# A change to a kernel

A Trainium2 kernel in Tile for eight cores. Each change is traced through the code before it is run; then its result is given, and at the end why.

## The inputs

From the reference program:

~~~python
D_MODEL = 1024
BATCH = 1
SEQ = 512
DEPTH = 1
GRID_W = 64
CTX_LEN = 256
CONV_W = 1024
CONV_K = 3
N_HEADS = 16
HEAD_DIM = 64
ATTN_W = N_HEADS * HEAD_DIM
WIN_ROWS_MAX = 8
WIN_COLS = 16
ROPE_BASE = 10000.0
EPS = 1e-6
N_BRANCH = 2
IN_SIZES = [CONV_W] * 4 + [ATTN_W] * 4 + [D_MODEL] * N_BRANCH
IN_COLS = sum(IN_SIZES)
K_OFF = 4 * CONV_W + ATTN_W
V_END = 4 * CONV_W + 3 * ATTN_W
kernel_name = "hybrid_gated_conv_neighbourhood_attn_block"
_drawn_inputs = setup_float32
def setup_float32(seed: int = 0) -> dict:
    key = jax.random.key(0)
    ks = jax.random.split(key, 16)
    f32 = jnp.float32
    nrm = lambda k, shape, s: jax.random.normal(k, shape, f32) * s
    return {
        "x": nrm(ks[0], (BATCH, SEQ, D_MODEL), 1.0),
        "c": nrm(ks[1], (BATCH, D_MODEL), 1.0),
        "ctx": nrm(ks[2], (BATCH, CTX_LEN, D_MODEL), 1.0),
        "c_ctx": nrm(ks[3], (D_MODEL,), 1.0),
        "w_mod": nrm(ks[4], (DEPTH, D_MODEL, 3 * D_MODEL), D_MODEL ** -0.5),
        "b_mod": nrm(ks[5], (DEPTH, 3 * D_MODEL), 0.02),
        "pre_g": 1.0 + nrm(ks[6], (DEPTH, D_MODEL), 0.05),
        "post_g": 1.0 + nrm(ks[7], (DEPTH, D_MODEL), 0.05),
        "w_in": nrm(ks[8], (DEPTH, D_MODEL, IN_COLS), D_MODEL ** -0.5),
        "conv_w": nrm(ks[9], (DEPTH, CONV_K, CONV_W), CONV_K ** -0.5),
        "conv_b": nrm(ks[10], (DEPTH, CONV_W), 0.02),
        "rpb": nrm(ks[11], (DEPTH, N_HEADS, 2 * WIN_ROWS_MAX - 1, 2 * WIN_COLS - 1), 0.1),
        "w_out_conv": nrm(ks[12], (DEPTH, CONV_W, D_MODEL), CONV_W ** -0.5),
        "w_out_attn": nrm(ks[13], (DEPTH, ATTN_W, D_MODEL), ATTN_W ** -0.5),
        "w_o": nrm(ks[14], (DEPTH, D_MODEL, D_MODEL), D_MODEL ** -0.5),
    }
def setup_float32(seed=0):
    import zlib
    import numpy as np
    out = dict(_drawn_inputs(seed))
    spreads = {}
    factors = {'conv_b': 8.0, 'rpb': 8.0}
    for name, (base, spread) in spreads.items():
        noise = np.random.default_rng([zlib.crc32(name.encode()), seed]).standard_normal(out[name].shape)
        drawn = base * np.exp(spread * noise) if base else spread * noise
        out[name] = __import__('jax').numpy.asarray(drawn.astype(out[name].dtype))
    for name, factor in factors.items():
        out[name] = (out[name] * factor).astype(out[name].dtype)
    return out
def setup_inputs():
    return {k: jnp.asarray(v).astype(jnp.bfloat16) for k, v in setup_float32(0).items()}
~~~

## The kernel

This version passes the check below.

~~~python
import numpy as np
import concourse.bass as bass
from concourse import mybir
from concourse.libnrt import PhysicalAddress, get_dma_mask_from_physical, logical_to_physical_core_id
from concourse.kernels.custom_comms.operand import DstId, remote_transfer
AL = ("core_a", "core_b", "hbm")
BF = mybir.dt.bfloat16
F32 = mybir.dt.float32
ACTF = mybir.ActivationFunctionType
ALU = mybir.AluOpType
AX = mybir.AxisListType
NEG = -1.0e30
def input_shard_spec():
    return {
        "w_mod": (None, None, AL),
        "b_mod": (None, AL),
        "conv_w": (None, None, AL),
        "conv_b": (None, AL),
        "rpb": (None, AL, None, None),
    }
def _const_tables():
    import ml_dtypes
    ident = np.eye(128, dtype=np.float32)
    rot = np.zeros((128, 128), np.float32)
    for h in range(2):
        for q in range(2):
            o = h * 64 + q * 32
            for i in range(16):
                rot[o + 16 + i, o + i] = -1.0
                rot[o + i, o + 16 + i] = 1.0
    gg, rr, jj = np.meshgrid(np.arange(8), np.arange(8), np.arange(8), indexing="ij")
    t = (rr * 64 + gg * 8 + jj).reshape(-1)
    inv = 10000.0 ** (-np.arange(0, 32, 2, dtype=np.float32) / 32)
    ar = (t // 64).astype(np.float32)[:, None] * inv
    ac = (t % 64).astype(np.float32)[:, None] * inv
    ang = np.concatenate([ar, ar, ac, ac], axis=-1).T
    ang = np.concatenate([ang, ang], axis=0)
    sel = np.zeros((8, 16, 2, 8, 8), np.float32)
    for r in range(8):
        for m in range(16):
            sel[r, 15 - m, m // 8, r, m % 8] = 1.0
    cs = np.concatenate([ident, rot, sel.reshape(128, 128)], axis=1)
    trig = np.concatenate([np.cos(ang), np.sin(ang)], axis=1)
    mask = np.full((2, 8, 8, 3, 32), NEG, np.float32)
    for ty, i in enumerate((0, 1, 3)):
        for m in range(16):
            c = 16 * i + m
            s = min(max(c - 8, 0), 48)
            for x in range(32):
                kc = 16 * i - 8 + x
                if 0 <= kc < 64 and s <= kc < s + 16:
                    mask[m // 8, :, m % 8, ty, x] = 0.0
    mask = mask.reshape(128, 96)
    pair = np.zeros((128, 128), np.float32)
    for i in range(128):
        pair[i, i % 32 :: 32] = 1.0
    b = ml_dtypes.bfloat16
    return cs.astype(b), trig.astype(b), mask.astype(b), pair
def kernel(tc, ins, outs):
    nc = tc.nc
    out = outs[0]
    G = [list(range(8))]
    cs_np, trig_np, mask_np, pair_np = _const_tables()
    cs_d = nc.inline_tensor(cs_np, name="c_cs")
    trig_d = nc.inline_tensor(trig_np, name="c_trig")
    mask_d = nc.inline_tensor(mask_np, name="c_mask")
    pair_d = nc.inline_tensor(pair_np, name="c_pair")
    mm = nc.tensor.matmul
    from contextlib import ExitStack
    with ExitStack() as es:
        P = es.enter_context(tc.sbuf_pool(name="persist", bufs=1))
        W = es.enter_context(tc.sbuf_pool(name="work", bufs=2))
        PS = es.enter_context(tc.psum_pool(name="ps", bufs=2))
        ET = mybir.EngineType
        es.enter_context(tc.manual_schedule(engines={ET.PE, ET.Activation, ET.DVE, ET.Pool, ET.SP}))
        def acc():
            return PS.tile([128, 512], F32, name="acc", tag="acc", bufs=2)
        def sbank(shape=(128, 512), dt=F32):
            return PS.tile(list(shape), dt, name="s", tag="s", bufs=4)
        mod = P.tile([128, 8, 6], F32, name="mod")
        uar = P.tile([128, 8, 64], BF, name="uar")
        gr = P.tile([128, 8, 2, 64], BF, name="gr")
        ubr = P.tile([128, 8, 64], BF, name="ubr")
        fin = P.tile([128, 2, 8, 256], BF, name="fin")
        cc = es.enter_context(tc.collective(replica_groups=G, shared_outs=[mod[:], uar[:], gr[:], ubr[:], fin[:]], sems=6))
        sems = list(cc.sems)
        def exchange(dst, src, **pattern):
            r0 = sems.pop(0)
            inc = cc.remote_dma_broadcast_einops(dst, src, remote_sem=r0, **pattern)
            cc.wait_inc(r0, inc, acquire=[dst])
        SYNC = mybir.DependencyInfo(mybir.DependencyClass.Sync, mybir.DependencyReason.DATA)
        NOSYNC = mybir.DependencyInfo(mybir.DependencyClass.NoSync, mybir.DependencyReason.DATA)
        packa = P.tile([16, 128], BF, name="packa")
        packc = P.tile([4, 128], BF, name="packc")
        pack = P.tile([11, 128], BF, name="pack")
        cs = P.tile([128, 384], BF, name="cs")
        ident, rot, sel = cs[:, 0:128], cs[:, 128:256], cs[:, 256:384]
        xs = P.tile([128, 6, 1024], BF, name="xs")
        xg = ins["x"][0].rearrange("(r t j) c -> t r j c", r=8, t=4)
        cr = ins["ctx"][0].rearrange("(t p) c -> t p c", p=128)
        wm = P.tile([128, 8, 384], BF, name="wm")
        wmr = ins["w_mod"][0].rearrange("(k p) c -> p k c", p=128)
        def load_x(t):
            nc.sync.dma_start(out=xs[:, t, :], in_=xg[t])
        wv = ins["w_in"][0].rearrange("(k p) (j c) -> p k j c", p=128, j=10)
        wt = {}
        late_loads = []
        def load_w(j, ks=(0, 8)):
            if j not in wt:
                wt[j] = P.tile([128, 8, 128], BF, name=f"w{j}")
            return nc.sync.dma_start(out=wt[j][:, ks[0] : ks[1], :], in_=wv[:, ks[0] : ks[1], j, bass.ds(pid * 128, 128)])
        eps = P.tile([128, 1], F32, name="eps")
        nc.vector.memset(eps[:], 1e-6)
        act0 = P.tile([128, 1], F32, name="act0")
        nc.scalar.activation(act0[:], eps[:], ACTF.Tanh)
        nc.scalar.dma_start(out=packa[0:8, :], in_=ins["c"][0, :].rearrange("(k p) -> k p", p=128))
        nc.scalar.dma_start(out=packa[8:16, :], in_=ins["c_ctx"][:].rearrange("(k p) -> k p", p=128))
        nc.scalar.dma_start(out=pack[8:11, :], in_=ins["b_mod"][0, :].rearrange("(k p) -> k p", p=128))
        nc.scalar.dma_start(out=pack[0:8, :], in_=ins["pre_g"][0, :].rearrange("(k p) -> k p", p=128))
        nc.gpsimd.dma_start(out=cs[:], in_=cs_d[:])
        load_x(0)
        load_x(1)
        nc.sync.dma_start(out=wm[:, 0:4, :], in_=wmr[:, 0:4, :])
        nc.sync.dma_start(out=wm[:, 4:8, :], in_=wmr[:, 4:8, :])
        load_x(2)
        load_x(3)
        pid = nc.sync.partition_id()
        load_w(5, (0, 4))
        late_loads.append(load_w(5, (4, 8)))
        load_w(4)
        T = P.tile([16, 30, 32], BF, name="T")
        nc.vector.memset(T[:], 0.0)
        wz = P.tile([128, 512], BF, name="wz")
        nc.vector.memset(wz[:], 0.0)
        r_ = ins["rpb"][0]
        src = bass.AP(tensor=r_.tensor, offset=0, ap=[[1, 8], [31, 30], [1, 24]])
        nc.gpsimd.dma_start(out=T[0:8, :, 8:32], in_=src)
        nc.gpsimd.dma_start(out=T[8:16, :, 0:24], in_=src)
        nc.gpsimd.dma_start(out=packc[0:3, :], in_=ins["conv_w"][0])
        nc.gpsimd.dma_start(out=packc[3:4, :], in_=ins["conv_b"][:])
        mask = P.tile([128, 3, 32], BF, name="mask")
        nc.gpsimd.dma_start(out=mask[:], in_=mask_d[:].rearrange("p (a c) -> p a c", a=3))
        trig = P.tile([128, 2, 512], BF, name="trig")
        cosT, sinT = trig[:, 0, :], trig[:, 1, :]
        nc.sync.dma_start(out=xs[:, 4, :], in_=cr[0])
        load_w(6)
        nc.sync.dma_start(out=xs[:, 5, :], in_=cr[1])
        nc.sync.dma_start(out=trig[:], in_=trig_d[:].rearrange("p (a b) -> p a b", a=2))
        pg = P.tile([128, 256], BF, name="pg")
        pgs = ins["post_g"][0]
        nc.sync.dma_start(out=pg[:], in_=bass.AP(tensor=pgs.tensor, offset=0, ap=[[256, 4], [0, 32], [1, 256]]))
        for j in (7, 1, 2, 3, 0):
            load_w(j)
        wg = P.tile([128, 8, 256], BF, name="wg")
        gv = ins["w_in"][0].rearrange("(k p) c -> p k c", p=128)
        nc.sync.dma_start(out=wg[:], in_=gv[:, :, bass.ds(pid * 256 + 8192, 256)])
        pair = P.tile([128, 128], F32, name="pair")
        nc.sync.dma_start(out=pair[:], in_=pair_d[:])
        wo, big = {}, []
        for nm in ("w_out_conv", "w_out_attn", "w_o"):
            wo[nm] = P.tile([128, 8, 1024], BF, name=nm)
            src = ins[nm][0].rearrange("(k p) c -> p k c", p=128)
            for q in range(4):
                d_ = nc.sync.dma_start(out=wo[nm][:, 2 * q : 2 * q + 2, :], in_=src[:, 2 * q : 2 * q + 2, :])
                if len(big) >= 3:
                    tc.add_manual_dep(d_.ins, big[-3].ins.name, SYNC, reason="keep the queues short for the exchanges")
                big.append(d_)
        xo = P.tile([128, 2, 256], BF, name="xo")
        for ph in range(2):
            nc.sync.dma_start(out=xo[:, ph, :], in_=ins["x"][0, bass.ds(pid * 64 + 32 * ph, 32), :].rearrange("t (q c) -> q t c", q=4))
        mhalf = P.tile([128, 8], F32, name="mhalf")
        nc.vector.memset(mhalf[:], -0.5)
        def after(op, *prev):
            for p_ in prev:
                tc.add_manual_dep(op.ins, p_.ins.name, NOSYNC, reason="order")
        wps = acc()
        def warm(n):
            for _ in range(n):
                mm(wps[:], wz[:, 0:128], wz[:], start=True, stop=True)
        hT = P.tile([128, 8, 768], BF, name="hT")
        junk = P.tile([128, 1024], BF, name="junk")
        junk2 = P.tile([128, 1024], BF, name="junk2")
        def square(dst, t, eng):
            if eng == "a":
                nc.scalar.activation(junk[:], xs[:, t, :], ACTF.Square, scale=1.0 / 32.0, accum_out=dst)
            else:
                nc.vector.scalar_tensor_tensor(junk2[:], xs[:, t, :], 1.0 / 1024.0, xs[:, t, :], op0=ALU.mult, op1=ALU.mult, accum_out=dst)
        def rstd(ssq, n=2, other=None):
            se = W.tile([128, n], F32, name="se", bufs=4)
            if other is None:
                nc.vector.tensor_scalar(se[:], ssq, 1e-6, None, op0=ALU.add)
            else:
                nc.vector.scalar_tensor_tensor(se[:], ssq, 1e-6, other, op0=ALU.add, op1=ALU.add)
            rs = W.tile([128, n], F32, name="rs", bufs=4)
            nc.gpsimd.tensor_tensor(rs[:], se[:], mhalf[:, 0:n], op=ALU.pow)
            return rs
        def normed(t, rs):
            xn = W.tile([128, 1024], BF, name="xn", bufs=4)
            nc.vector.tensor_scalar(xn[:], xs[:, t, :], rs, None, op0=ALU.mult)
            return xn
        warm(7)
        pk_ps = PS.tile([128, 32], BF, name="pk_ps", tag="o", bufs=1)
        nc.tensor.transpose(pk_ps[:, 0:16], packa[:], ident[0:16, 0:16])
        cola = P.tile([128, 16], F32, name="cola")
        nc.vector.tensor_copy(cola[:], pk_ps[:, 0:16])
        nc.gpsimd.memset(fin[:], 0.0)
        ssq0 = W.tile([128, 2], F32, name="ssq", bufs=3)
        ssq1 = W.tile([128, 1], F32, name="ssq1")
        square(ssq0[:, 0:1], 0, "a")
        square(ssq0[:, 1:2], 1, "v")
        tc0 = W.tile([128, 16], F32, name="tc0")
        nc.scalar.activation(tc0[:], cola[:], ACTF.Tanh, scale=0.5)
        square(ssq1[:, 0:1], 2, "a")
        ssq3 = W.tile([128, 2], F32, name="ssq", bufs=3)
        nc.scalar.activation(junk[:, 0:512], xs[:, 3, 0:512], ACTF.Square, scale=1.0 / 32.0, accum_out=ssq3[:, 0:1])
        silu2 = P.tile([128, 16], BF, name="silu2")
        nc.vector.scalar_tensor_tensor(silu2[:], tc0[:], 1.0, cola[:], op0=ALU.add, op1=ALU.mult)
        rs0 = rstd(ssq0[:])
        warm(7)
        pb_ps = PS.tile([128, 16], BF, name="pb_ps", tag="o", bufs=1)
        nc.tensor.transpose(pb_ps[:, 0:11], pack[:], ident[0:11, 0:11])
        cols = P.tile([128, 11], F32, name="cols")
        nc.vector.tensor_copy(cols[:], pb_ps[:, 0:11])
        xt_ps = [sbank((128, 2, 512), BF) for i in range(4)]
        def x_tr(t, xn):
            for k in range(8):
                dst = xt_ps[k // 2][:, k % 2, 128 * t : 128 * t + 128].rearrange("p (g r j) -> p r g j", g=2, r=8)
                nc.tensor.transpose(dst, xn[:, 128 * k : 128 * k + 128], ident)
        xn0, xn1 = normed(0, rs0[:, 0:1]), normed(1, rs0[:, 1:2])
        rs2 = rstd(ssq1[:], 1)
        sl = silu2[:].rearrange("p (t k) -> p k t", t=2)
        mod_ps = PS.tile([128, 3, 2], F32, name="mod_ps", tag="o", bufs=1)
        for j in range(3):
            for k in range(8):
                mod_mm = mm(mod_ps[:, j, :], wm[:, k, 128 * j : 128 * j + 128], sl[:, k, :], start=(k == 0), stop=(k == 7))
        x_tr(0, xn0)
        x_tr(1, xn1)
        modl = P.tile([128, 3, 2], F32, name="modl")
        dm = nc.vector.scalar_tensor_tensor(modl[:], mod_ps[:], 0.5, cols[:, 8:11].unsqueeze(2).to_broadcast([128, 3, 2]), op0=ALU.mult, op1=ALU.add)
        nc.vector.scalar_tensor_tensor(junk2[:, 0:512], xs[:, 3, 512:1024], 1.0 / 1024.0, xs[:, 3, 512:1024], op0=ALU.mult, op1=ALU.mult, accum_out=ssq3[:, 1:2])
        for d in late_loads:
            tc.add_manual_dep(d.ins, dm.ins.name, SYNC, reason="keep the queues short for the exchange")
        exchange(mod[:], modl[:].rearrange("p a b -> p (a b)"), repeat="R p f -> S p R f")
        modv = mod[:].rearrange("p r (j t) -> p (r j) t", t=2)
        rs3 = rstd(ssq3[:, 0:1], 1, ssq3[:, 1:2])
        xn2 = normed(2, rs2[:])
        xn3 = normed(3, rs3[:])
        warm(2)
        x_tr(2, xn2)
        x_tr(3, xn3)
        Tb = P.tile([128, 2, 8, 32], BF, name="Tb")
        Tv = T[:].rearrange("p (h d) x -> p h d x", h=2)
        for r in range(8):
            nc.gpsimd.dma_start(out=Tb[16 * r : 16 * r + 16], in_=Tv[:, :, 7 - r : 15 - r, :])
        sfac = P.tile([128, 2, 8], F32, name="sfac")
        for t in range(2):
            nc.vector.scalar_tensor_tensor(sfac[:, t, :], modv[:, 8:16, t], 1.0, cols[:, 0:8], op0=ALU.add, op1=ALU.mult)
        def modulate(a, b, t, srcs, plan):
            for k, e in plan:
                if e == "a":
                    nc.scalar.activation(hT[:, k, a:b], srcs[k], ACTF.Identity, scale=sfac[:, t, k : k + 1], bias=modv[:, k, t : t + 1])
                else:
                    nc.vector.tensor_scalar(hT[:, k, a:b], srcs[k], sfac[:, t, k : k + 1], modv[:, k, t : t + 1], op0=ALU.mult, op1=ALU.add)
        K_ORDER = (0, 2, 1, 4, 3, 5, 6, 7)
        modulate(0, 512, 0, [xt_ps[k // 2][:, k % 2, :] for k in range(8)], [(k, "a" if k in (2, 3, 6) else "v") for k in K_ORDER])
        gtb = P.tile([128, 8], BF, name="gtb")
        nc.vector.tensor_copy(gtb[:], modv[:, 16:24, 0])
        pc_ps = PS.tile([128, 8], BF, name="pc_ps", tag="o", bufs=1)
        nc.tensor.transpose(pc_ps[:, 0:4], packc[:], ident[0:4, 0:4])
        cwh = P.tile([128, 4], F32, name="cwh")
        nc.vector.tensor_scalar(cwh[:], pc_ps[:, 0:4], 0.5, None, op0=ALU.mult)
        def proj(j, a=None, ks=range(8)):
            a = a or acc()
            for k in ks:
                mm(a[:], wt[j][:, k, :], hT[:, k, 0:512], start=(k == 0), stop=(k == 7))
            return a
        kT = P.tile([128, 512], BF, name="kT")
        qT = P.tile([128, 512], BF, name="qT")
        ka, qa = acc(), acc()
        LAG = 4
        for n in range(8 + LAG):
            for a, j, m in ((ka, 5, n), (qa, 4, n - LAG)):
                if 0 <= m < 8:
                    mm(a[:], wt[j][:, K_ORDER[m], :], hT[:, K_ORDER[m], 0:512], start=(m == 0), stop=(m == 7))
        ssqc = W.tile([128, 2], F32, name="ssq", bufs=3)
        square(ssqc[:, 0:1], 4, "a")
        ct_ps = [sbank((128, 4, 256), BF) for i in range(2)]
        def ctx_tr(t, xn):
            for k in range(8):
                nc.tensor.transpose(ct_ps[k // 4][:, k % 4, 128 * (t - 4) : 128 * (t - 4) + 128], xn[:, 128 * k : 128 * k + 128], ident)
        lins = [W.tile([128, 512], BF, name="lin") for _ in range(2)]
        nc.scalar.mul(lins[0][:], ka[:], 1.0)
        square(ssqc[:, 1:2], 5, "a")
        rsc = rstd(ssqc[:])
        xn4, xn5 = normed(4, rsc[:, 0:1]), normed(5, rsc[:, 1:2])
        nc.scalar.mul(lins[1][:], qa[:], 0.125)
        def rot_mm(lin):
            rp = sbank()
            mm(rp[:], rot, lin[:], start=True, stop=True)
            return rp
        def rope(dst, lin, rp):
            t1 = W.tile([128, 512], BF, name="t1")
            nc.vector.tensor_mul(t1[:], lin[:], cosT)
            t2 = W.tile([128, 512], BF, name="t2")
            nc.vector.tensor_mul(t2[:], rp[:], sinT)
            nc.vector.tensor_add(dst[:], t1[:], t2[:])
        vv = P.tile([128, 6, 128], BF, name="vv")
        va = sbank()
        def v_blk(blk):
            for k in range(8):
                mm(va[:, 128 * blk : 128 * blk + 128], hT[:, k, 128 * blk - 64 : 128 * blk + 64], wt[6][:, k, :], start=(k == 0), stop=(k == 7))
        v_blk(1)
        v_blk(2)
        rpk = rot_mm(lins[0])
        rope(kT, lins[0], rpk)
        v_blk(3)
        rpq = rot_mm(lins[1])
        rope(qT, lins[1], rpq)
        for k in range(8):
            for e, g in ((0, 7), (64, 0)):
                mm(va[e : e + 64, 0:128], hT[:, k, 64 * g : 64 * g + 64], wt[6][:, k, :], start=(k == 0), stop=(k == 7))
        nc.scalar.mul(vv[:, 0:4, :].rearrange("p b c -> p (b c)"), va[:], 0.5)
        szb = P.tile([128, 512], BF, name="szb")
        zb = proj(7)
        tz = W.tile([128, 512], BF, name="tz")
        nc.scalar.activation(tz[:], zb[:], ACTF.Tanh, scale=0.5)
        ctx_tr(4, xn4)
        ctx_tr(5, xn5)
        modulate(512, 768, 1, [ct_ps[k // 4][:, k % 4, :] for k in range(8)], [(k, "a" if k in (4, 5, 6) else "v") for k in (0, 4, 1, 2, 5, 3, 6, 7)])
        cg = proj(1)
        bp = PS.tile([128, 2, 8, 32], F32, name="bp", tag="tp", bufs=1)
        for h in range(2):
            mm(bp[:, h], sel, Tb[:, h], start=True, stop=True)
        brs = []
        for h in range(2):
            braw = W.tile([128, 4, 8, 8], BF, name="braw")
            nc.scalar.copy(braw[:], bp[:, h].rearrange("p r (g j) -> p g r j", g=4))
            brs.append(braw)
        bias = P.tile([128, 2, 3, 4, 64], BF, name="bias")
        for ty in range(3):
            for h in range(2):
                mk = mask[:, ty, :].rearrange("p (g o j) -> p g o j", g=4, o=1).to_broadcast([128, 4, 8, 8])
                nc.gpsimd.tensor_tensor(bias[:, h, ty].rearrange("p g (r j) -> p g r j", r=8), brs[h][:], mk, op=ALU.add)
        nc.vector.scalar_tensor_tensor(szb[:], tz[:], 1.0, zb[:], op0=ALU.add, op1=ALU.mult)
        cgs = W.tile([128, 512], BF, name="cgs")
        nc.scalar.copy(cgs[:], cg[:])
        ca = acc()
        for n, k in enumerate((0, 4, 1, 2, 5, 3, 6, 7)):
            mm(ca[:, 0:256], wt[5][:, k, :], hT[:, k, 512:768], start=(n == 0), stop=(n == 7))
        gm = sbank((128, 256))
        for b in range(2):
            for q in range(4):
                mm(gm[32 * q : 32 * q + 32, 128 * b : 128 * b + 128], gtb[:, 2 * q + b : 2 * q + b + 1].to_broadcast([128, 32]), ident, start=True, stop=True)
        kcT = P.tile([128, 256], BF, name="kcT")
        for blk in range(2):
            for k in range(8):
                mm(ca[:, 256 + 128 * blk : 384 + 128 * blk], hT[:, k, 512 + 128 * blk : 640 + 128 * blk], wt[6][:, k, :], start=(k == 0), stop=(k == 7))
        gp = P.tile([128, 256], BF, name="gp")
        nc.vector.tensor_mul(gp[:], gm[:], pg[:])
        nc.scalar.copy(kcT[:], ca[:, 0:256])
        nc.scalar.mul(vv[:, 4:6, :].rearrange("p b c -> p (b c)"), ca[:, 256:512], 0.5)
        ub = P.tile([128, 8, 64], BF, name="ub")
        ubv = ub[:].rearrange("p r (g j) -> p r g j", g=8)
        gv3 = lambda a: a.rearrange("p (g r j) -> p g r j", g=8, r=8)
        nat = lambda a: a.rearrange("p (r g j) -> p g r j", g=8, r=8)
        edge_p = {}
        for i in (0, 3):
            for h in range(2):
                e = P.tile([128, 512], BF, name=f"ep{i}{h}")
                nc.gpsimd.memset(e[:, 0:64] if i == 0 else e[:, 448:512], 0.0)
                edge_p[i, h] = e
        hs = [slice(64 * h, 64 * h + 64) for h in range(2)]
        class Tile_:
            def __init__(s, i):
                s.i = i
                s.g0, s.g1 = max(2 * i - 1, 0), min(2 * i + 3, 8)
                s.nw = 64 * (s.g1 - s.g0)
                s.ty = (0, 1, 1, 2)[i]
                s.wlo = {0: 64, 3: 256}.get(i, 0)
                s.clo = 0 if i == 3 else 256
                s.lo, s.hi = min(s.wlo, s.clo), max(s.wlo + s.nw, s.clo + 256)
                s.vblk = [(0, 1, 4, 5), (1, 2, 4, 5), (2, 3, 4, 5), (4, 5, 3, 0)][i]
                s.q = slice(128 * i, 128 * i + 128)
            def scores(s):
                gk = 1 if s.i == 0 else 0
                s.S = [sbank() for _ in range(2)]
                w = slice(s.wlo, s.wlo + s.nw)
                for h in range(2):
                    mm(s.S[h][:, w], ident, bias[:, h, s.ty].rearrange("p a b -> p (a b)")[:, 64 * gk : 64 * gk + s.nw], start=True, stop=False)
                for h in range(2):
                    mm(s.S[h][:, w], qT[hs[h], s.q], kT[hs[h], 64 * s.g0 : 64 * s.g1], start=False, stop=True)
                for h in range(2):
                    mm(s.S[h][:, s.clo : s.clo + 256], qT[hs[h], s.q], kcT[hs[h], :], start=True, stop=True)
                s.p, s.sm = [], []
                for h in range(2):
                    nmx = W.tile([128, 1], F32, name="nmx", bufs=4)
                    nc.vector.tensor_reduce(nmx[:], s.S[h][:, s.lo : s.hi], axis=AX.X, op=ALU.max, negate=True)
                    p = W.tile([128, 512], BF, name="p", bufs=4)
                    sm = W.tile([128, 1], F32, name="sm", bufs=4)
                    nc.scalar.activation(p[:, s.lo : s.hi], s.S[h][:, s.lo : s.hi], ACTF.Exp, bias=nmx[:], accum_out=sm[:])
                    s.p.append(p)
                    s.sm.append(sm)
            def normalise(s):
                s.pn = []
                for h in range(2):
                    rc = W.tile([128, 1], F32, name="rc", bufs=4)
                    nc.vector.reciprocal(rc[:], s.sm[h][:])
                    pn = edge_p.get((s.i, h)) or W.tile([128, 512], BF, name="pn", bufs=4)
                    nc.vector.tensor_scalar(pn[:, s.lo : s.hi], s.p[h][:, s.lo : s.hi], rc[:], None, op0=ALU.mult)
                    s.pn.append(pn)
            def flip(s):
                s.tp = PS.tile([128, 2, 4, 128], BF, name="tp", tag="tp", bufs=1)
                s.pt = W.tile([128, 2, 4, 128], BF, name="pt", bufs=2)
                for h in range(2):
                    for b in range(4):
                        nc.tensor.transpose(s.tp[:, h, b, :], s.pn[h][:, 128 * b : 128 * b + 128], ident)
                nc.vector.tensor_copy(s.pt[:, 0], s.tp[:, 0])
                nc.scalar.copy(s.pt[:, 1], s.tp[:, 1])
            def values(s):
                o = PS.tile([128, 128], F32, name="o", tag="o", bufs=1)
                for b, vb in enumerate(s.vblk):
                    for h in range(2):
                        mm(o[hs[h], :], vv[:, vb, hs[h]], s.pt[:, h, b, :], start=(b == 0), stop=(b == 3))
                g = 2 * s.i
                nc.vector.tensor_mul(ubv[:, :, g : g + 2].rearrange("p r g j -> p g r j"), o[:].rearrange("p (g r j) -> p g r j", g=2, r=8), szb[:, s.q].rearrange("p (g r j) -> p g r j", g=2, r=8))
        u = P.tile([128, 514], BF, name="u")
        nc.gpsimd.memset(u[:, 0:1], 0.0)
        nc.gpsimd.memset(u[:, 513:514], 0.0)
        gs = P.tile([128, 8, 2, 64], BF, name="gs")
        def gate_piece(t):
            ga = acc()
            for k in range(8):
                mm(ga[:], wg[:, k, 128 * t : 128 * t + 128], hT[:, k, 0:512], start=(k == 0), stop=(k == 7))
            gt_ = W.tile([128, 512], F32, name="gt_")
            nc.scalar.activation(gt_[:], ga[:], ACTF.Tanh, scale=0.5)
            return gt_
        def gate_affine(t, gt_):
            nc.gpsimd.tensor_scalar(gs[:, :, t, :].rearrange("p s (g j) -> p g s j", g=8), gv3(gt_[:]), 0.5, 0.5, op0=ALU.mult, op1=ALU.add)
        def a2a(dst, src):
            exchange(dst, src, rearrange="R p S f -> S p R f")
        q_ = [Tile_(i) for i in range(4)]
        q_[0].scores()
        xi = proj(2)
        q_[0].normalise()
        q_[1].scores()
        za = proj(3)
        nc.vector.tensor_mul(nat(u[:, 1:513]), gv3(xi[:]), gv3(cgs[:]))
        q_[1].normalise()
        q_[0].flip()
        cv0 = W.tile([128, 512], F32, name="cv0", bufs=1)
        nc.gpsimd.tensor_scalar(cv0[:], u[:, 0:512], cwh[:, 0:1], cwh[:, 3:4], op0=ALU.mult, op1=ALU.add)
        cv1 = W.tile([128, 512], F32, name="cv1", bufs=1)
        nc.gpsimd.tensor_scalar(cv1[:], u[:, 1:513], cwh[:, 1:2], None, op0=ALU.mult)
        c01 = W.tile([128, 512], F32, name="c01", bufs=1)
        nc.gpsimd.tensor_tensor(c01[:], cv0[:], cv1[:], op=ALU.add)
        cv2 = W.tile([128, 512], F32, name="cv2", bufs=1)
        nc.gpsimd.tensor_scalar(cv2[:], u[:, 2:514], cwh[:, 2:3], None, op0=ALU.mult)
        cv = W.tile([128, 512], F32, name="cv", bufs=1)
        nc.gpsimd.tensor_tensor(cv[:], c01[:], cv2[:], op=ALU.add)
        q_[2].scores()
        bg = proj(0, ks=range(4))
        q_[1].flip()
        ta = W.tile([128, 512], BF, name="ta")
        nc.scalar.activation(ta[:], za[:], ACTF.Tanh, scale=0.5)
        q_[0].values()
        q_[2].normalise()
        sza = W.tile([128, 512], BF, name="sza")
        nc.vector.scalar_tensor_tensor(sza[:], ta[:], 1.0, za[:], op0=ALU.add, op1=ALU.mult)
        q_[3].scores()
        proj(0, bg, range(4, 8))
        q_[1].values()
        q_[2].flip()
        q_[3].normalise()
        bz = W.tile([128, 512], BF, name="bz")
        nc.vector.tensor_mul(nat(bz[:]), gv3(bg[:]), gv3(sza[:]))
        ua = P.tile([128, 512], BF, name="ua")
        nc.vector.tensor_mul(ua[:], cv[:], bz[:])
        a2a(uar[:], ua[:].rearrange("p (s f) -> p s f", s=8))
        gate_affine(0, gate_piece(0))
        q_[2].values()
        q_[3].flip()
        gt1 = gate_piece(1)
        q_[3].values()
        a2a(ubr[:], ub[:])
        gate_affine(1, gt1)
        a2a(gr[:].rearrange("p a b c -> p a (b c)"), gs[:].rearrange("p a b c -> p a (b c)"))
        ya = acc()
        for ob in range(8):
            for cb in range(8):
                mm(ya[:, 64 * ob : 64 * ob + 64], wo["w_out_conv"][:, cb, 128 * ob : 128 * ob + 128], uar[:, cb, :], start=(cb == 0), stop=(cb == 7))
        m1 = P.tile([128, 8, 64], BF, name="m1")
        nc.vector.tensor_mul(m1[:], ya[:].rearrange("p (a b) -> p a b", a=8), gr[:, 0:4].rearrange("p a b c -> p (a b) c"))
        mg = P.tile([128, 8, 64], BF, name="mg")
        yo = [None, None]
        ov = out[0].rearrange("(a h p) (q c) -> h q p a c", h=2, p=32, q=4)
        def y_b(lo, hi):
            n = hi - lo
            yb = acc()[:, 0 : 64 * n].rearrange("p (a b) -> p a b", a=n)
            for ob in range(lo, hi):
                for cb in range(8):
                    mm(yb[:, ob - lo, :], wo["w_out_attn"][:, cb, 128 * ob : 128 * ob + 128], ubr[:, cb, :], start=(cb == 0), stop=(cb == 7))
            m2 = W.tile([128, 4, 64], BF, name="m2")
            nc.vector.tensor_mul(m2[:, 0:n], yb, gr[:, 4:8].rearrange("p a b c -> p (a b) c")[:, lo:hi])
            nc.vector.tensor_add(mg[:, lo:hi], m1[:, lo:hi], m2[:, 0:n])
        def w_o(ph, ks):
            if ks[0] == 0:
                yo[ph] = sbank((128, 256))
            for k in ks:
                for q in range(4):
                    mm(yo[ph][32 * q : 32 * q + 32, :], mg[:, k, 32 * ph : 32 * ph + 32], wo["w_o"][:, k, 256 * q : 256 * q + 256], start=(k == 0), stop=(k == 7))
        yg, ssy, rsy = {}, {}, {}
        def gated(ph):
            ssy[ph] = W.tile([128, 1], F32, name="ssqy")
            nc.scalar.activation(junk[:, 0:256], yo[ph][:], ACTF.Square, scale=1.0 / 32.0, accum_out=ssy[ph][:])
            yg[ph] = W.tile([128, 256], F32, name="yg")
            nc.vector.tensor_mul(yg[ph][:], yo[ph][:], gp[:])
        def row_rstd(ph):
            sp = PS.tile([128, 1], F32, name="sp", tag="o", bufs=1)
            mm(sp[:], pair[:], ssy[ph][:], start=True, stop=True)
            rt = W.tile([128, 1], F32, name="rt")
            nc.scalar.activation(rt[:], sp[:], ACTF.Sqrt, bias=eps[:])
            rsy[ph] = W.tile([128, 1], F32, name="rsy")
            nc.vector.reciprocal(rsy[ph][:], rt[:])
        def finish(ph):
            ot = P.tile([128, 256], BF, name=f"ot{ph}")
            nc.vector.scalar_tensor_tensor(ot[:], yg[ph][:], rsy[ph][:], xo[:, ph, :], op0=ALU.mult, op1=ALU.add)
            return ot
        def to_rank0(ph, ot):
            for arm in tc.SwitchCoreId([ET.Pool], n=512):
                node, me, rank = arm.node_id_4, int(arm) % 128, arm.logical % 8
                phys = [logical_to_physical_core_id(arm.logical - rank + r, node, trn_type="TRN2") for r in range(8)]
                pa = PhysicalAddress.from_phys(phys[0], node_id=node)
                masks = [get_dma_mask_from_physical(p_, phys[0]) for p_ in phys]
                cc.remote_dma_fused(
                    [
                        remote_transfer(
                            dst_ids=[DstId(rid=pa.rid, pnc=pa.pnc)],
                            dma_engine_mask=masks[rank],
                            remote_sem=sems[ph].sem,
                            src=ot[:],
                            dst=fin[:, ph, rank],
                        )
                    ]
                )
                if rank == 0:
                    cc.wait_inc(sems[ph], sum(bin(m).count("1") for m in masks), acquire=[fin[:, ph]])
            for q in range(4):
                nc.sync.dma_start(out=ov[ph, q], in_=fin[32 * q : 32 * q + 32, ph])
        rt0 = W.tile([128, 1], F32, name="rt")
        nc.scalar.activation(rt0[:], eps[:], ACTF.Sqrt)
        y_b(0, 4)
        y_b(4, 7)
        y_b(7, 8)
        w_o(0, range(8))
        gated(0)
        w_o(1, range(0, 6))
        row_rstd(0)
        to_rank0(0, finish(0))
        w_o(1, range(6, 8))
        gated(1)
        row_rstd(1)
        to_rank0(1, finish(1))
~~~

## The check

Each version is built for the chip and then run in the instruction-level simulator with its race detector on. The run must end, and the outputs must be finite and agree with the reference within bounds. A version can fail by a data race, a semaphore race, a deadlock, NaN or inf, wrong values, a read of memory that it has not written, or a refusal by the build. The simulator fills memory that was never written with NaN and refuses most reads of bytes that still belong to an earlier tile. Tile gives a tile its slot at its first write; tiles of one tag take their slots in the order in which the code first writes them, while other ready work may be reordered; a deadlock over slots is found when the kernel is built.

## Change 1, to the kernel above

~~~diff
--- before.py
+++ after.py
@@ -203,7 +203,6 @@
         nc.tensor.transpose(pk_ps[:, 0:16], packa[:], ident[0:16, 0:16])
         cola = P.tile([128, 16], F32, name="cola")
         nc.vector.tensor_copy(cola[:], pk_ps[:, 0:16])
-        nc.gpsimd.memset(fin[:], 0.0)
         ssq0 = W.tile([128, 2], F32, name="ssq", bufs=3)
         ssq1 = W.tile([128, 1], F32, name="ssq1")
         square(ssq0[:, 0:1], 0, "a")
~~~

### Trace

1. The diff has one hunk. It removes `nc.gpsimd.memset(fin[:], 0.0)` from the Pool stream, between the `cola` copy and the `ssq0` tile. It touches `fin`, a [128, 2, 8, 256] bf16 tile of 8192 bytes per partition in pool `persist`. No PSUM bank, semaphore, tag, shape or index changes.

2. Accesses to `fin`, in program order, after the removal. It is allocated as `fin = P.tile([128, 2, 8, 256], BF, name="fin")` and listed in `shared_outs=[mod[:], uar[:], gr[:], ubr[:], fin[:]]`. The remote writes are `dst=fin[:, ph, rank]`. The wait is `cc.wait_inc(sems[ph], ..., acquire=[fin[:, ph]])`. The reads are `nc.sync.dma_start(out=ov[ph, q], in_=fin[32 * q : 32 * q + 32, ph])`. The removed memset was the only local write.

3. Does the tile still get a slot and a first writer for the builder? `mod`, `uar`, `gr` and `ubr` have no local write either: they are in `shared_outs` and are filled by an exchange whose wait carries `acquire=[dst]`. `fin` has the same pair, since the arm for rank 0 is traced with its acquire. The text shows no address question that the memset alone answered.

4. Who writes `fin` on rank 0? In `to_rank0(0, ...)` each of the eight ranks sends `ot` of [128, 256] to `phys[0]`, into `fin[:, 0, rank]`. Ranks 0, 3 and 7 fill slices 0, 3 and 7, and the rest fill the other five. Together they cover all of `fin[:, 0]`, 8 x 256 elements on 128 partitions. Phase 1 covers `fin[:, 1]` the same way. The wait total sums the bits of all eight masks, so it counts every sender. Rank 0 thus reads only written bytes without the memset, and its values do not depend on the zeros.

5. Who writes `fin` on ranks 1 to 7? Every transfer has `dst_ids=[DstId(rid=pa.rid, pnc=pa.pnc)]`, and `pa` comes from `phys[0]`. No transfer goes to another core. On ranks 1 to 7 the remote writers number zero, and after the change the local writers number zero too.

6. Do ranks 1 to 7 read it? The `for q in range(4)` loop stands at the indentation of the `for arm` loop, not inside `if rank == 0`. It is therefore issued on SP by every core: q = 0 reads partitions 0 to 31, q = 1 partitions 32 to 63, q = 3 partitions 96 to 127. With ph = 0 and 1 that makes eight DMAs per core, each over [32, 8, 256] elements, and together they read the whole tile. On rank 3, for example, the first reads `fin[0:32, 0]`, 4096 bytes on each of 32 partitions, that nothing wrote.

7. Could something else on those cores have put data there? `persist` has `bufs=1` and `fin` has its own name, so no other tile shares its tag. `es` keeps the pool open to the end. Before the change the zeros were what these DMAs copied out; the memset therefore served exactly the seven cores that receive nothing. The bytes now hold the NaN fill of never-written memory.

8. Does removal take a needed order away on the Pool queue? The neighbours are the DMA issues for `mask` and others before it, and `nc.gpsimd.tensor_tensor(rs[:], ...)` in `rstd(ssq0[:])` after it. The latter waits for `se` from Vector and reads `mhalf`, not `fin`. The `to_rank0` transfers read `ot`. Nothing took an order from the memset except accesses to `fin` itself, and a write-after-write between the zeros and incoming data now has one party fewer. No race or cycle arises.

9. What does the unwritten read produce? Each of the seven cores' output DMAs takes source bytes never written. If the simulator stops at the read, that is the first failure; if it only copies, NaN arrives in those cores' `out`. Rank 0's numbers would stay right either way. The printed lines do not show whether other cores' outputs are compared, but a read of memory not written is itself a listed failure.

10. Forecast: one fault, certain on every schedule, is the store from `fin` on ranks 1 to 7 with no writer. It is met at the first `ov[0, 0]` store. The read of unwritten memory comes before any NaN in an output, so it ranks first, with NaN in the output as the alternative form.

Verdict before the run: it reads memory that it has not written, or goes out of bounds (chance of passing: 8 in 100).

### Result

The version read memory that it had not written, or went out of bounds.

~~~text
concourse.bass_interp.WorkerFailure: Worker process crashed during simulation: 2 (exit code 1), 3 (exit code 1), 4 (exit code 1), 5 (exit code 1), 6 (exit code 1), 7 (exit code 1), 8 (exit code 1)
Worker 2 raised RuntimeError: Attempt to read data for sbuf tensor fin_109 (id: 10) accessed memory that's uninitialized
(The other workers' errors are in this exception's `raised`, and on stderr.)
~~~

## Trying a fix

Steps 5, 6 and 9 found this fault: the message's `fin_109` is `fin`, and workers 2 to 8, likely ranks 1 to 7, store it with no writer. A repair must fill it there; broadcasting `ot` does so and keeps every core's `out` finite, unlike a store on rank 0 alone.

~~~diff
--- before.py
+++ after.py
@@ -526,22 +526,5 @@
             return ot
         def to_rank0(ph, ot):
-            for arm in tc.SwitchCoreId([ET.Pool], n=512):
-                node, me, rank = arm.node_id_4, int(arm) % 128, arm.logical % 8
-                phys = [logical_to_physical_core_id(arm.logical - rank + r, node, trn_type="TRN2") for r in range(8)]
-                pa = PhysicalAddress.from_phys(phys[0], node_id=node)
-                masks = [get_dma_mask_from_physical(p_, phys[0]) for p_ in phys]
-                cc.remote_dma_fused(
-                    [
-                        remote_transfer(
-                            dst_ids=[DstId(rid=pa.rid, pnc=pa.pnc)],
-                            dma_engine_mask=masks[rank],
-                            remote_sem=sems[ph].sem,
-                            src=ot[:],
-                            dst=fin[:, ph, rank],
-                        )
-                    ]
-                )
-                if rank == 0:
-                    cc.wait_inc(sems[ph], sum(bin(m).count("1") for m in masks), acquire=[fin[:, ph]])
+            exchange(fin[:, ph], ot[:], repeat="R p f -> S p R f")
             for q in range(4):
                 nc.sync.dma_start(out=ov[ph, q], in_=fin[32 * q : 32 * q + 32, ph])
~~~

Each core now receives all eight [128, 256] pieces before its four stores of a phase, since `exchange` acquires `fin[:, ph]`. The pattern is that of `mod`, with 256 elements in place of 6. Four of six semaphores are used earlier, so two remain for two pops. The residual risk is a limit of the broadcast on a half of `fin` as destination, or a check of the extra traffic; both look small. Chance of passing: 86 in 100.

The patched version passed the check.

The run confirms that `fin[:, ph]` filled by `exchange` on every core passes; the patched version was not run on a chip. The patch cures the fault but gives up delivery to rank 0 alone: all eight cores now receive every piece. "A repair must fill it there" is false: keeping the stores off ranks 1 to 7 would end the read too. Whether their `out` then counts as finite was not run.

## Why change 1 failed

The deciding rule comes from the check: a store whose source is SBUF memory that was never written fails, whatever the values are used for. No wait can stand in for a writer, since `cc.wait_inc` only declares a count and writes no data. Before the change the memset supplied a writer on every core.

On a chip, the core at rank 0 would get all its slices, and the other seven would store leftover SBUF bytes to their own `out`.

The trace in hindsight. Steps 5 and 6 decided it, and both hold. Step 9 left open whether the simulator stops at the read or copies NaN onward; the message shows that it stops. The failing run also settles that the build accepts `fin` with no local writer, the question of step 3. The first kernel passes with zeros stored on the seven cores, which speaks against a comparison of their values with the reference; whether those outputs must be finite stays open, because the patched version fills them with real data. The trace named no second fault.

To carry over. When an initialising memset of a buffer filled by remote writes is removed, list for each core who else writes it, and check whether cores outside the destination set still run the reads that follow the rank branch.
